# A change to a kernel

A Trainium2 kernel in Tile for eight cores. Each change is traced through the code before it is run; then its result is given, and at the end why.

## The inputs

From the reference program:

~~~python
D_MODEL = 1024
BATCH = 1
SEQ = 1024
DEPTH = 1
EPS = 1e-6
SC_WIDTH = 1024
SC_CONV_WIDTH = 3
SSM_D_INNER = 1024
SSM_HEADDIM = 64
SSM_HEADS = SSM_D_INNER // SSM_HEADDIM
SSM_GROUPS = 4
SSM_HPG = SSM_HEADS // SSM_GROUPS
SSM_STATE = 128
SSM_CONV_WIDTH = 4
SSM_CHUNK = 128
SSM_CONV_DIM = SSM_D_INNER + 2 * SSM_GROUPS * SSM_STATE
GLA_HEADS = 4
GLA_KEY_DIM = D_MODEL // 2
GLA_VAL_DIM = D_MODEL
GLA_HEAD_K = GLA_KEY_DIM // GLA_HEADS
GLA_HEAD_V = GLA_VAL_DIM // GLA_HEADS
GLA_GATE_RANK = 16
GLA_GATE_NORMALIZER = 16.0
GLA_CHUNK = 64
N_BRANCHES = 3
D_FF = 4 * D_MODEL
SPLIT_SIZES = (
    SC_WIDTH, SC_WIDTH, SC_WIDTH,
    SSM_D_INNER, SSM_CONV_DIM, SSM_HEADS,
    GLA_KEY_DIM, GLA_KEY_DIM, GLA_VAL_DIM, GLA_VAL_DIM, GLA_GATE_RANK,
    N_BRANCHES * D_MODEL,
)
IN_WIDTH = 12320
kernel_name = "hybrid_conv_ssd_gla_block"
_drawn_inputs = setup_float32
def setup_float32(seed: int = 0) -> dict:
    key = jax.random.key(0)
    ks = jax.random.split(key, 24)
    f32 = jnp.float32
    def nrm(k, shape, scale):
        return jax.random.normal(k, shape, f32) * scale
    dt0 = jnp.exp(jax.random.uniform(ks[7], (DEPTH, SSM_HEADS), f32, math.log(1e-3), math.log(1e-1)))
    return {
        "x": nrm(ks[0], (BATCH, SEQ, D_MODEL), 1.0),
        "norm_mix_w": 1.0 + nrm(ks[1], (DEPTH, D_MODEL), 0.02),
        "w_in": nrm(ks[2], (DEPTH, D_MODEL, IN_WIDTH), D_MODEL ** -0.5),
        "conv_a_w": nrm(ks[3], (DEPTH, SC_CONV_WIDTH, SC_WIDTH), SC_CONV_WIDTH ** -0.5),
        "w_out_a": nrm(ks[4], (DEPTH, SC_WIDTH, D_MODEL), SC_WIDTH ** -0.5),
        "ssm_conv_w": nrm(ks[5], (DEPTH, SSM_CONV_WIDTH, SSM_CONV_DIM), SSM_CONV_WIDTH ** -0.5),
        "ssm_conv_b": nrm(ks[6], (DEPTH, SSM_CONV_DIM), 0.02),
        "ssm_dt_bias": dt0 + jnp.log(-jnp.expm1(-dt0)),
        "ssm_a_log": jnp.log(jax.random.uniform(ks[8], (DEPTH, SSM_HEADS), f32, 1.0, 16.0)),
        "ssm_d": 1.0 + nrm(ks[9], (DEPTH, SSM_HEADS), 0.1),
        "ssm_norm_w": 1.0 + nrm(ks[10], (DEPTH, SSM_D_INNER), 0.02),
        "w_out_ssm": nrm(ks[11], (DEPTH, SSM_D_INNER, D_MODEL), SSM_D_INNER ** -0.5),
        "gla_w_gk2": nrm(ks[12], (DEPTH, GLA_GATE_RANK, GLA_KEY_DIM), GLA_GATE_RANK ** -0.5),
        "gla_b_gk": nrm(ks[13], (DEPTH, GLA_KEY_DIM), 0.1),
        "gla_norm_w": 1.0 + nrm(ks[14], (DEPTH, GLA_HEAD_V), 0.02),
        "w_out_gla": nrm(ks[15], (DEPTH, GLA_VAL_DIM, D_MODEL), GLA_VAL_DIM ** -0.5),
        "w_o": nrm(ks[16], (DEPTH, D_MODEL, D_MODEL), D_MODEL ** -0.5),
        "norm_mlp_w": 1.0 + nrm(ks[17], (DEPTH, D_MODEL), 0.02),
        "w_mlp_up": nrm(ks[18], (DEPTH, D_MODEL, D_FF), D_MODEL ** -0.5),
        "w_mlp_down": nrm(ks[19], (DEPTH, D_FF, D_MODEL), D_FF ** -0.5),
        "norm_f_w": 1.0 + nrm(ks[20], (D_MODEL,), 0.02),
    }
def setup_float32(seed=0):
    import zlib
    import numpy as np
    out = dict(_drawn_inputs(seed))
    spreads = {}
    factors = {'ssm_conv_b': 4.13,
     'ssm_norm_w': 6.615,
     'gla_b_gk': 4.717,
     'gla_norm_w': 8.0,
     'norm_mlp_w': 3.618,
     'norm_f_w': 2.96}
    for name, (base, spread) in spreads.items():
        noise = np.random.default_rng([zlib.crc32(name.encode()), seed]).standard_normal(out[name].shape)
        drawn = base * np.exp(spread * noise) if base else spread * noise
        out[name] = __import__('jax').numpy.asarray(drawn.astype(out[name].dtype))
    for name, factor in factors.items():
        out[name] = (out[name] * factor).astype(out[name].dtype)
    return out
def setup_inputs():
    return {k: jnp.asarray(v).astype(jnp.bfloat16) for k, v in setup_float32(0).items()}
~~~

## The kernel

This version passes the check below. Parts that the changes do not touch are left out, as marked.

~~~python
from concourse import mybir
import concourse.bass as bass
from concourse.masks import make_identity
from concourse.replica_groups import CoreAddress, get_dma_mask_from_physical, logical_to_physical_core_id
F32, BF = mybir.dt.float32, mybir.dt.bfloat16
AF = mybir.ActivationFunctionType
ALU = mybir.AluOpType
PE = mybir.EngineType.PE
SP = mybir.EngineType.SP
PL = mybir.EngineType.Pool
ALL8 = [list(range(8))]
MC = ("core_a", "core_b", "hbm")
G4 = ("core_b", "hbm")
EPS = 1e-6
OFF_Z, OFF_XS, OFF_B, OFF_C, OFF_DT = 3072, 4096, 5120, 5632, 6144
OFF_Q, OFF_K, OFF_V, OFF_G, OFF_GK, OFF_GATE = 6160, 6672, 7184, 8208, 9232, 9248
def input_shard_spec():
    return {
        "conv_a_w": (None, None, MC),
        "ssm_dt_bias": (None, G4),
        "ssm_a_log": (None, G4),
        "ssm_d": (None, G4),
        "ssm_norm_w": (None, G4),
        "gla_w_gk2": (None, None, G4),
        "gla_b_gk": (None, G4),
    }
def kernel(tc, ins, outs):
    nc = tc.nc
    pid = nc.partition_id()
    w_in = ins["w_in"]
    mm = nc.tensor.matmul
    V, S, P = nc.vector, nc.scalar, nc.gpsimd
    def wcols(start, n):
        return w_in[0, :, bass.ds(start, n)].rearrange("(k p) c -> p k c", p=128)
    with (
        tc.manual_schedule(engines={PE, SP, PL}),
        tc.sbuf_pool(name="long", bufs=1) as L,
    ):
        slot = [L.tile([128, 8, 1024], BF, name="slot%d" % i) for i in range(7)]
        xs, wA = slot[4], slot[5][:, :, 0:384].rearrange("p k (b c) -> p k b c", c=128)
        for j in range(8):
            nc.sync.dma_start(out=xs[:, j, :], in_=ins["x"][0, 128 * j:128 * j + 128, :])
            if j in (1, 2, 3):
                nc.sync.dma_start(out=wA[:, :, j - 1, :], in_=wcols(1024 * (j - 1) + pid * 128, 128))
        vp = L.tile([19, 128], BF, name="vp")
        nc.scalar.dma_start(out=vp[0:8, :], in_=ins["norm_mix_w"][0, :].rearrange("(a b) -> a b", b=128))
        nc.scalar.dma_start(out=vp[8:16, :], in_=ins["norm_mlp_w"][0, :].rearrange("(a b) -> a b", b=128))
        nc.scalar.dma_start(out=vp[16:19, :], in_=ins["conv_a_w"][0, :, :])
        ident = L.tile([128, 128], BF, name="ident")
        make_identity(nc, ident[:])
        neghalf = L.tile([128, 1], F32, name="neghalf")
        P.memset(neghalf[:], -0.5)
        negone = L.tile([128, 1], F32, name="negone")
        P.memset(negone[:], -1.0)
        recvA = L.tile([128, 8, 128], BF, name="recvA")
        recvY = L.tile([128, 8, 2, 128], BF, name="recvY")
        sendY = L.tile([128, 8, 2, 128], BF, name="sendY")
        recvG = L.tile([128, 8, 5, 128], BF, name="recvG")
        VT = L.tile([128, 19], F32, name="VT")
        ob = sendY[:].rearrange("p a b c -> p (a b c)")[:, 0:1024]
        def rstd_of(pool, ms, eps, tag, e=-0.5):
            r = pool.tile([128, 1], F32, name="rs_" + tag)
            P.tensor_scalar(r[:], ms, eps, None, ALU.add)
            P.tensor_tensor(r[:], r[:], (neghalf if e == -0.5 else negone)[:], ALU.pow)
            return r
        def load_rows(t, src, behind=None):
            v = src.rearrange("(k p) c -> p k c", p=128)
            for i in range(2):
                d = nc.sync.dma_start(out=t[:, 4 * i:4 * i + 4, :], in_=v[:, 4 * i:4 * i + 4, :])
                if behind is not None:
                    tc.add_manual_dep(d.ins, behind.ins.name, mybir.DependencyInfo(mybir.DependencyClass.Sync, mybir.DependencyReason.DATA), reason="bulk load behind the exchange")
            return t
        def upw(i):
            return ins["w_mlp_up"][0, :, 1024 * i:1024 * i + 1024]
        def gate(b, c, n):
            if b == 0 and c < 4:
                return recvG[:, c:c + n, 0, :]
            p0 = 16 + 8 * b + c
            return recvG[:].rearrange("p a b c -> p (a b) c")[:, p0:p0 + n, :]
        def body(a, cc):
            with tc.sbuf_pool(name="h", bufs=1) as H:
                hT = H.tile([128, 8, 1024], BF, name="hT")
                body2(a, cc, hT)
        def body2(a, cc, hT):
            acc = hT[:, 0:2, :].rearrange("p a b -> p (a b)").bitcast(F32).rearrange("p (a b) -> p a b", b=128)
            sA, sY, sG = cc.sems
            g = nc.s_assert_within(pid - 4 * a, 0, 3, skip_runtime_bounds_check_because="inside the arm of this half of the cores")
            ng = (1, 5)[a]
            with tc.sbuf_pool(name="s1", bufs=1) as A:
                sendA = A.tile([128, 8, 128], BF, name="sendA")
                sendG = A.tile([128, 8, ng, 128], BF, name="sendG")
                T = lambda n, shape, d=BF: (n, A.tile(shape, d, name=n))
# ... lines 93 to 98 left out
                if a == 0:
                    C = dict(common + [
# ... lines 101 to 112 left out
                else:
                    C = dict(common + [
# ... lines 115 to 130 left out
                (ssm_loads, gla_loads)[a](nc, ins, g, wcols, C)
                woA = load_rows(slot[0], ins["w_out_a"][0])
                woB = load_rows(slot[1], ins["w_out_ssm"][0])
                woC = load_rows(slot[2], ins["w_out_gla"][0])
                wo = load_rows(slot[3], ins["w_o"][0])
                up2 = load_rows(slot[6], upw(2))
                with (
                    tc.sbuf_pool(name="s1w", bufs=2) as W,
                    tc.psum_pool(name="ps0", bufs=2) as Q0,
                ):
                    UA = W.tile([128, 1026], BF, name="UA", bufs=1)
                    diagA = W.tile([128, 3, 128], BF, name="diagA", bufs=1)
                    V.memset(UA[:, 0:2], 0.0)
                    pv = Q0.tile([128, 19], BF, name="pv", bufs=1)
                    nc.tensor.transpose(pv[:], vp[:], ident[0:19, 0:19])
                    V.tensor_copy(VT[:], pv[:])
                    for k in range(3):
                        V.tensor_scalar(diagA[:, k, :], ident[:], VT[:, 16 + k:17 + k], None, ALU.mult)
                    def stageT(j):
                        junk = W.tile([128, 1024], BF, name="junk")
                        ss = W.tile([128, 1], F32, name="ssx")
                        S.activation(junk[:], xs[:, j, :], AF.Square, scale=1.0 / 32, accum_out=ss[:])
                        r = rstd_of(W, ss[:], EPS, "x")
                        dr = W.tile([128, 128], BF, name="dr")
                        V.tensor_scalar(dr[:], ident[:], r[:], None, ALU.mult)
                        pt = Q0.tile([128, 8, 128], F32, name="pt")
                        for k in range(8):
                            mm(pt[:, k, :], lhsT=xs[:, j, 128 * k:128 * k + 128], rhs=dr[:], start=True, stop=True)
                        for q in range(2):
                            V.tensor_tensor(hT[:, 4 * q:4 * q + 4, 128 * j:128 * j + 128], pt[:, 4 * q:4 * q + 4, :], VT[:, 4 * q:4 * q + 4].unsqueeze(2).to_broadcast([128, 4, 128]), ALU.mult)
                    def stageA(j):
                        pa = Q0.tile([128, 3, 128], F32, name="pa")
                        for b in range(3):
                            for k in range(8):
                                mm(pa[:, b, :], lhsT=wA[:, k, b, :], rhs=hT[:, k, 128 * j:128 * j + 128], start=(k == 0), stop=(k == 7))
                        ax = W.tile([128, 2, 128], BF, name="ax")
                        S.copy(ax[:], pa[:, 0:2, :])
                        V.tensor_tensor(UA[:, 2 + 128 * j:130 + 128 * j], pa[:, 2, :], ax[:, 0, :], ALU.mult)
                        return ax
                    def stageA2(j, ax):
                        pu = Q0.tile([128, 128], F32, name="pu", bufs=1)
                        for k in range(3):
                            mm(pu[:], lhsT=diagA[:, k, :], rhs=UA[:, 128 * j + k:128 * j + k + 128], start=(k == 0), stop=(k == 2))
                        V.tensor_tensor(sendA[:, j, :], pu[:], ax[:, 1, :], ALU.mult)
                    stageT(0)
                    stageT(1)
                    early = (ssm_early, gla_early)[a](nc, C, hT, ident, Q0)
                    prev = None
                    for j in range(8):
                        cur = stageA(j)
                        if j in early:
                            early[j]()
                        if j + 2 < 8:
                            stageT(j + 2)
                        if prev is not None:
                            stageA2(j - 1, prev)
                        prev = cur
                    stageA2(7, prev)
                    early[8]()
                up = [load_rows(slot[4 + i], upw(i)) for i in range(2)]
                inc = cc.remote_dma_broadcast_einops(recvA[:], sendA[:], remote_sem=sA, rearrange="R p S f -> S p R f")
                cc.wait_inc(sA, inc, acquire=[recvA[:]])
                def t_out(pool, psum, yn, j, nw):
                    po = psum.tile([128, 2, 128], BF, name="pto", bufs=1)
                    for t in range(2):
                        nc.tensor.transpose(po[:, t, :], yn[:, 128 * t:128 * t + 128], ident[:])
                    for t in range(2):
                        S.activation(sendY[:, j, t, :], po[:, t, :], AF.Copy, scale=nw[:, t:t + 1])
                incs = []
                def send_g():
                    incs.append(cc.remote_dma_broadcast_einops(recvG[:, :, 0:ng, :], sendG[:], remote_sem=sG, rearrange="R p S t f -> S p R t f"))
                pyA = []
                def proj_a(m0, psum, n):
                    for c in range(m0, m0 + n):
                        if c % 4 == 0:
                            pyA.append(psum.tile([128, 4, 128], F32, name="pbig", bufs=2))
                        for k in range(8):
                            mm(pyA[-1][:, c % 4, :], lhsT=woA[:, k, 128 * c:128 * c + 128], rhs=recvA[:, k, :], start=(k == 0), stop=(k == 7))
                def finish(last):
                    inc = cc.remote_dma_broadcast_einops(recvY[:], sendY[:], remote_sem=sY, rearrange="R p S t f -> S p R t f")
                    cc.wait_inc(sY, inc, acquire=[recvY[:]])
                    cc.wait_inc(sG, incs[0], acquire=[recvG[:]])
                    for h in range(2):
                        e = V.scalar_tensor_tensor(acc[:, 4 * h:4 * h + 4, :], gate(0, 4 * h, 4), 1.0, pyA[h][:], ALU.add, ALU.mult)
                        tc.add_manual_dep(e.ins, last.ins.name, mybir.DependencyInfo(mybir.DependencyClass.NoSync, mybir.DependencyReason.DATA), reason="merge behind the last chunk")
                (ssm_arm, gla_arm)[a](tc, nc, g, C, hT, ident, sendY, sendG, rstd_of, t_out, proj_a, send_g, finish)
                sent = cc.last_trigger
            with (
                tc.sbuf_pool(name="row", bufs=1, reuse_waits="tile") as R,
            ):
                slotb = R.tile([128, 8, 1024], BF, name="slotb")
                xown = R.tile([128, 1024], BF, name="xown")
                dx = nc.sync.dma_start(out=xown[:], in_=ins["x"][0, bass.ds(pid * 128, 128), :])
                tc.add_manual_dep(dx.ins, sent.ins.name, mybir.DependencyInfo(mybir.DependencyClass.Sync, mybir.DependencyReason.DATA), reason="load behind the exchange")
                nfb = R.tile([128, 1024], BF, name="nfb")
                nc.sync.dma_start(out=nfb[:], in_=ins["norm_f_w"][:].unsqueeze(0).to_broadcast([128, 1024]))
                mT = R.tile([128, 8, 128], BF, name="mT")
                x1 = R.tile([128, 1024], F32, name="x1")
                with tc.psum_pool(name="psr", bufs=3, reuse_waits="tile") as QR, tc.sbuf_pool(name="roww", bufs=2, reuse_waits="tile") as RW:
                    up.append(up2)
                    up.append(load_rows(slot[0], upw(3), sent))
                    dnw = lambda i: ins["w_mlp_down"][0, 1024 * i:1024 * i + 1024, :]
                    dn = [load_rows(slotb, dnw(0), sent)]
                    for b, (w, rhs) in enumerate((
                        (woB, lambda k: recvY[:, k // 2, k % 2, :]),
                        (woC, lambda k: recvY[:, 4 + k // 2, k % 2, :]),
                    ), 1):
                        n = 4 // b
                        for h in range(2 * b):
                            py = QR.tile([128, n, 128], F32, name="py")
                            for m in range(n):
                                c = 128 * (n * h + m)
                                for k in range(8):
                                    mm(py[:, m, :], lhsT=w[:, k, c:c + 128], rhs=rhs(k), start=(k == 0), stop=(k == 7))
                            hs = slice(n * h, n * h + n)
                            tmp = RW.tile([128, n, 128], F32, name="tmp")
                            V.scalar_tensor_tensor(tmp[:], gate(b, n * h, n), 1.0, py[:], ALU.add, ALU.mult)
                            V.tensor_tensor((mT if b == 2 else acc)[:, hs, :], tmp[:], acc[:, hs, :], ALU.add)
                        dn.append(load_rows(slot[b], dnw(b), sent))
                    dn.append(load_rows(hT, dnw(3), sent))
                    def hpiece(n):
                        pt2 = QR.tile([128, 2, 128], BF, name="pt2", bufs=2)
                        for t in range(2):
                            c = 256 * n + 128 * t
                            nc.tensor.transpose(pt2[:, t, :], x1b[:, c:c + 128], ident[:])
                        V.tensor_tensor(h2T[:, 2 * n:2 * n + 2, :], pt2[:], VT[:, 8 + 2 * n:10 + 2 * n].unsqueeze(2).to_broadcast([128, 2, 128]), ALU.mult)
                    aT = R.tile([128, 32, 128], BF, name="aT")
                    ss2 = R.tile([128, 4], F32, name="ss2")
                    x1b = R.tile([128, 1024], BF, name="x1b")
                    h2T = R.tile([128, 8, 128], BF, name="h2T")
                    def wo_mm(px, n, ks):
                        for k in ks:
                            mm(px[:], lhsT=mT[:, k, :], rhs=wo[:, k, 256 * n:256 * n + 256], start=(k == 0), stop=(k == 7))
                    def wo_out(px, n):
                        ns = slice(256 * n, 256 * n + 256)
                        V.scalar_tensor_tensor(x1[:, ns], px[:], 0.5, xown[:, ns], ALU.mult, ALU.add)
                        S.copy(x1b[:, ns], x1[:, ns])
                    px = [QR.tile([128, 256], F32, name="px", bufs=2) for n in range(2)]
                    for ks in (range(0, 6), range(6, 8)):
                        for n in range(2):
                            wo_mm(px[n], n, ks)
                    wo_out(px[0], 0)
                    wo_out(px[1], 1)
                    for n in (2, 3):
                        p = QR.tile([128, 256], F32, name="px", bufs=2)
                        wo_mm(p, n, range(8))
                        wo_out(p, n)
                        if n == 2:
                            hpiece(0)
                            hpiece(1)
                    hpiece(2)
                    pu0 = QR.tile([128, 4, 128], F32, name="py")
                    def up0(ks):
                        for f in range(4):
                            for k in ks:
                                mm(pu0[:, f, :], lhsT=up[0][:, k, 128 * f:128 * f + 128], rhs=h2T[:, k, :], start=(k == 0 and f == 0), stop=(k == 7 and f == 3))
# ... lines 287 to 289 left out
                    rl = R.tile([128, 4, 128], BF, name="rl0")
                    S.activation(rl[:], pu0[:], AF.Relu)
                    V.tensor_tensor(aT[:, 0:4, :], rl[:], rl[:], ALU.mult)
                    for n in range(4):
                        ns = slice(256 * n, 256 * n + 256)
                        jk = RW.tile([128, 256], BF, name="jk", bufs=1)
                        S.activation(jk[:], x1[:, ns], AF.Square, scale=1.0 / 32, accum_out=ss2[:, n:n + 1])
                    sst = R.tile([128, 1], F32, name="sst")
                    V.reduce_sum(sst[:], ss2[:], mybir.AxisListType.X)
                    r1q = rstd_of(R, sst[:], EPS, "m", -1.0)
                with tc.psum_pool(name="psm", bufs=3, reuse_waits="tile") as QM, tc.sbuf_pool(name="mlpw", bufs=3, reuse_waits="tile") as MW:
                    for f4 in range(1, 8):
                        pu = QM.tile([128, 4, 128], F32, name="pu2")
                        w = up[f4 // 2]
                        for f in range(4):
                            c = 512 * (f4 % 2) + 128 * f
                            for k in range(8):
                                mm(pu[:, f, :], lhsT=w[:, k, c:c + 128], rhs=h2T[:, k, :], start=(k == 0), stop=(k == 7))
                        rl = MW.tile([128, 4, 128], BF, name="rl")
                        S.activation(rl[:], pu[:], AF.Relu)
                        V.tensor_tensor(aT[:, 4 * f4:4 * f4 + 4, :], rl[:], rl[:], ALU.mult)
                    pd = [QM.tile([128, 512], F32, name="pd%d" % n, bufs=1) for n in range(2)]
                    x2 = R.tile([128, 1024], F32, name="x2")
                    pd2 = QM.tile([128, 256], F32, name="pd2", bufs=1)
                    x2w = R.tile([128, 1024], F32, name="x2w")
                    ss3 = R.tile([128, 3], F32, name="ss3")
                    for i, (lo, n) in enumerate(((0, 512), (512, 256), (768, 256))):
                        ns = slice(lo, lo + n)
                        po = (pd[0][:], pd[1][:, 0:256], pd2[:])[i]
                        for kt in range(32):
                            mm(po, lhsT=aT[:, kt, :], rhs=dn[kt // 8][:, kt % 8, ns], start=(kt == 0), stop=(kt == 31))
                        V.scalar_tensor_tensor(x2[:, ns], po, r1q[:], x1[:, ns], ALU.mult, ALU.add)
                        jk = MW.tile([128, 512], BF, name="jk2")
                        S.activation(jk[:, 0:n], x2[:, ns], AF.Square, scale=1.0 / 32, accum_out=ss3[:, i:i + 1])
                        V.tensor_tensor(x2w[:, ns], x2[:, ns], nfb[:, ns], ALU.mult)
                    sst3 = R.tile([128, 1], F32, name="sst3")
                    V.reduce_sum(sst3[:], ss3[:], mybir.AxisListType.X)
                    r3 = rstd_of(R, sst3[:], EPS, "f")
                    V.tensor_scalar(ob[:, 0:640], x2w[:, 0:640], r3[:], None, ALU.mult)
                    S.activation(ob[:, 640:1024], x2w[:, 640:1024], AF.Copy, scale=r3[:])
        with tc.collective(replica_groups=ALL8, shared_outs=[recvA[:], recvY[:], recvG[:]], sems=3) as cc:
            with tc.If(pid < 4) as cmp:
                body(0, cc)
            with cmp.Else():
                body(1, cc)
        og = slot[4]
        with tc.collective(replica_groups=ALL8, shared_outs=[og[:]], sems=1) as cc:
            (recv,) = cc.sems
            for arm in tc.SwitchCoreId([PL], n=128):
                root = arm.logical - arm.logical % 8
                phys = [logical_to_physical_core_id(root + r, 0) for r in range(8)]
                to = CoreAddress.from_physical(phys[0])
                masks = [get_dma_mask_from_physical(p, phys[0]) for p in phys]
                r = arm.logical % 8
                cc.remote_dma(og[:, r, :], ob, remote_sem=recv, pid=to.pnc, routing_id=to.rid, dma_engine_mask=masks[r])
                if r == 0:
                    cc.wait_inc(recv, sum(m.bit_count() for m in masks), acquire=[og[:]])
        nc.sync.dma_start(out=outs[0][0, :, :].rearrange("(r p) f -> p r f", p=128), in_=og[:])
def ssm_loads(nc, ins, g, wcols, C):
    wd, wx, wz, wg, vs, brow, hp = C["w3"], C["w0"], C["w1"], C["w2"], C["vs"], C["brow"], C["hp"]
    ld = nc.sync.dma_start
    ld(out=wd[:, :, 0:4], in_=wcols(g * 4 + OFF_DT, 4))
    for i, n in enumerate(("ssm_dt_bias", "ssm_a_log", "ssm_d")):
        ld(out=hp[:, i, :], in_=ins[n][0:1, :].to_broadcast([128, 4]))
    ld(out=wx[:, :, 0:256], in_=wcols(g * 256 + OFF_XS, 256))
    ld(out=wx[:, :, 256:384], in_=wcols(g * 128 + OFF_B, 128))
    ld(out=wx[:, :, 384:512], in_=wcols(g * 128 + OFF_C, 128))
    cw, cb = ins["ssm_conv_w"], ins["ssm_conv_b"]
    for t, base in enumerate((g * 256, g * 256 + 128, g * 128 + 1024, g * 128 + 1536)):
        ld(out=vs[4 * t:4 * t + 4, :], in_=cw[0, :, bass.ds(base, 128)])
    ld(out=vs[16:18, :], in_=ins["ssm_norm_w"][0, :].rearrange("(a b) -> a b", b=128))
    ld(out=brow[:, 0:256], in_=cb[0:1, bass.ds(g * 256, 256)])
    ld(out=brow[:, 256:384], in_=cb[0:1, bass.ds(g * 128 + 1024, 128)])
    ld(out=brow[:, 384:512], in_=cb[0:1, bass.ds(g * 128 + 1536, 128)])
    ld(out=wz[:], in_=wcols(g * 256 + OFF_Z, 256))
    ld(out=wg[:, :, 0:128], in_=wcols(g * 128 + OFF_GATE, 128))
def gla_loads(nc, ins, h, wcols, C):
    wk, wqk, wv, wg, gk2, vg_ = C["w3"], C["w1"], C["w0"], C["w2"], C["gk2"], C["vs"]
    ld = nc.sync.dma_start
    ld(out=wk[:], in_=wcols(OFF_GK, 16))
    ld(out=gk2[:], in_=ins["gla_w_gk2"][0, :, :])
    ld(out=vg_[0:1, :], in_=ins["gla_b_gk"][0:1, :])
    ld(out=vg_[1:3, :], in_=ins["gla_norm_w"][0, :].rearrange("(a b) -> a b", b=128))
    ld(out=wg[:], in_=wcols(h * 640 + (OFF_GATE + 512), 640))
    ld(out=wqk[:, :, 0:128], in_=wcols(h * 128 + OFF_Q, 128))
    ld(out=wqk[:, :, 128:256], in_=wcols(h * 128 + OFF_K, 128))
    ld(out=wv[:, :, 0:256], in_=wcols(h * 256 + OFF_V, 256))
    ld(out=wv[:, :, 256:512], in_=wcols(h * 256 + OFF_G, 256))
def ssm_early(nc, C, hT, ident, Q0):
    mm = nc.tensor.matmul
    V, S, P = nc.vector, nc.scalar, nc.gpsimd
    P.memset(C["triU"][:], 1.0)
    P.affine_select(out=C["triU"][:], in_=C["triU"][:], compare_op=ALU.is_ge, fill=0.0, base=0, pattern=[[1, 128]], channel_multiplier=-1)
# ... lines 383 to 385 left out
    P.affine_select(out=C["mneg"][:], in_=C["mneg"][:], compare_op=ALU.is_ge, fill=-1e30, base=0, pattern=[[1, 128]], channel_multiplier=-1)
    dv, dt, dta, Aexp, hp, wd = C["dv"], C["dt"], C["dta"], C["Aexp"], C["hp"], C["w3"]
    v84 = lambda t, n=8: t.rearrange("p (j h) -> p j h", h=4)
    bc = lambda t, n: t.unsqueeze(1).to_broadcast([128, n, 4])
    def half(c):
        pd = Q0.tile([128, 16], F32, name="pv", bufs=1)
        for i in range(4):
            j = 4 * c + i
            for k in range(8):
                mm(pd[:, 4 * i:4 * i + 4], lhsT=hT[:, k, 128 * j:128 * j + 128], rhs=wd[:, k, 0:4], start=(k == 0), stop=(k == 7))
        V.tensor_tensor(v84(dv[:, 16 * c:16 * c + 16]), v84(pd[:]), bc(hp[:, 0, :], 4), ALU.add)
    def fin():
        S.activation(dt[:], dv[:], AF.Softplus)
        S.activation(Aexp[:], hp[:, 1, :], AF.Exp)
        V.scalar_tensor_tensor(v84(dta[:]), v84(dt[:]), -1.0, bc(Aexp[:], 8), ALU.mult, ALU.mult)
    return {4: lambda: half(0), 7: lambda: half(1), 8: fin}
def gla_early(nc, C, hT, ident, Q0):
    mm = nc.tensor.matmul
    V, S, P = nc.vector, nc.scalar, nc.gpsimd
    gl, G, gm, es, VG = C["gl"], C["G"], C["gm"], C["es"], C["VG"]
    P.memset(C["mask"][:], 1.0)
    P.affine_select(out=C["mask"][:], in_=C["mask"][:], compare_op=ALU.is_ge, fill=0.0, base=0, pattern=[[1, 128]], channel_multiplier=-1)
    P.memset(C["rst"][:], 1.0)
    P.memset(C["rst"][:, :, 0:1], 0.0)
    def low(c):
        if c == 0:
            pv = Q0.tile([128, 3], BF, name="pv", bufs=1)
            nc.tensor.transpose(pv[:], C["vs"][0:3, :], ident[0:3, 0:3])
            V.tensor_copy(VG[:], pv[:])
            V.tensor_scalar(C["nw"][:], VG[:, 1:3], 0.5, None, ALU.mult)
            V.tensor_scalar(C["nb"][:], VG[:, 0:1], -1.0, None, ALU.mult)
        cs = slice(512 * c, 512 * c + 512)
        p = Q0.tile([16, 512], F32, name="pv", bufs=1)
        for k in range(8):
            mm(p[:], lhsT=C["w3"][:, k, :], rhs=hT[:, k, cs], start=(k == 0), stop=(k == 7))
        S.copy(gl[:, cs], p[:])
    def chain(c):
        cs, c4 = slice(512 * c, 512 * c + 512), slice(4 * c, 4 * c + 4)
        sp = C["sp%d" % c]
        p = Q0.tile([128, 512], F32, name="pv", bufs=1)
        mm(p[:], lhsT=C["gk2"][:], rhs=gl[:, cs], start=True, stop=True)
        S.activation(sp[:], p[:], AF.Softplus, scale=-1.0, bias=C["nb"][:])
        V.tensor_tensor_scan(G[:].rearrange("p a b -> p (a b)"), C["rst"][:].rearrange("p a b -> p (a b)"), sp[:], 0.0, ALU.mult, ALU.add)
        V.tensor_copy(gm[:, 0, c4], G[:, :, 127])
        V.tensor_tensor(gm[:, 1, c4], G[:, :, 127], G[:, :, 63], ALU.subtract)
        V.tensor_copy(gm[:, 2, c4], G[:, :, 63])
        D = sp[:].rearrange("p (a b) -> p a b", b=128)
        V.tensor_tensor(D, G[:], gm[:, 2, c4].unsqueeze(2).to_broadcast([128, 4, 128]), ALU.subtract)
        S.activation(C["Ek"][:, c4, :], D, AF.Exp, scale=1.0 / 16)
        S.activation(C["Eq"][:, c4, :], D, AF.Exp, scale=-1.0 / 16)
        S.activation(es[:, :, c4], gm[:, :, c4], AF.Exp, scale=-1.0 / 16)
    return {4: lambda: low(0), 5: lambda: chain(0), 6: lambda: low(1), 7: lambda: chain(1), 8: lambda: None}
def ssm_arm(tc, nc, g, C, hT, ident, sendY, sendG, rstd_of, t_out, proj_a, send_g, finish):
    mm = nc.tensor.matmul
    V, S, P = nc.vector, nc.scalar, nc.gpsimd
    with (
        tc.sbuf_pool(name="sa", bufs=1, reuse_waits="tile") as A,
        tc.sbuf_pool(name="sw", bufs=2, reuse_waits="tile") as W,
        tc.psum_pool(name="sps", bufs=1, reuse_waits="tile") as Q,
    ):
        wd, wx, wz, wg = C["w3"], C["w0"], C["w1"], C["w2"]
        vs, brow, hp, onesb, mneg, triU, ones = C["vs"], C["brow"], C["hp"], C["onesb"], C["mneg"], C["triU"], C["ones"]
        sel = A.tile([96, 32], BF, name="sel")
        V.tensor_tensor(sel[:], ident[0:96, 0:32], ident[0:96, 32:64], ALU.add)
        V.tensor_tensor(sel[:], sel[:], ident[0:96, 64:96], ALU.add)
        U = A.tile([128, 4, 1027], BF, name="U")
        V.memset(U[:, :, 0:3], 0.0)
        dt, dta = C["dt"], C["dta"]
        st = {}
        Sst = A.tile([128, 256], F32, name="Sst")
        bs = lambda j: slice(128 * j, 128 * j + 128)
        hb = lambda t, j: t[:, 4 * j:4 * j + 4].unsqueeze(2).to_broadcast([128, 4, 64])
        v464 = lambda t: t.rearrange("p (h c) -> p h c", c=64)
        def proj(j):
            px = Q.tile([128, 4, 128], F32, name="pbig", bufs=2)
            for t in range(4):
                for k in range(8):
                    mm(px[:, t, :], lhsT=wx[:, k, bs(t)], rhs=hT[:, k, bs(j)], start=(k == 0), stop=(k == 7))
            S.copy(U[:, :, 3 + 128 * j:131 + 128 * j], px[:])
        def zproj(j):
            pz = Q.tile([128, 256], F32, name="pbig", bufs=2)
            for k in range(8):
                mm(pz[:], lhsT=hT[:, k, bs(j)], rhs=wz[:, k, :], start=(k == 0), stop=(k == 7))
            tz = W.tile([128, 256], BF, name="tz", bufs=1)
            S.activation(tz[:], pz[:], AF.Tanh, scale=0.5)
            sz = W.tile([128, 256], BF, name="sz", bufs=3)
            V.scalar_tensor_tensor(sz[:], tz[:], 1.0, pz[:], ALU.add, ALU.mult)
            st["sz", j] = sz
        def gproj(j):
            pg = Q.tile([128, 128], F32, name="pbig", bufs=2)
            for k in range(8):
                mm(pg[:], lhsT=wg[:, k, 0:128], rhs=hT[:, k, bs(j)], start=(k == 0), stop=(k == 7))
            S.activation(sendG[:, j, 0, :], pg[:], AF.Tanh, scale=0.5)
        def conv(j):
            p1 = Q.tile([128, 384], F32, name="pc1")
# ... lines 481 to 484 left out
            p2 = Q.tile([128, 2, 128], F32, name="pc2")
# ... lines 486 to 489 left out
            t2 = W.tile([128, 2, 128], BF, name="t2", bufs=1)
            S.activation(t2[:], p2[:], AF.Tanh)
            s2 = W.tile([128, 2, 128], BF, name="s2")
            V.scalar_tensor_tensor(s2[:], t2[:], 1.0, p2[:], ALU.add, ALU.mult)
            t1 = W.tile([128, 384], BF, name="t1", bufs=1)
            S.activation(t1[:], p1[:], AF.Tanh)
            s1 = W.tile([128, 384], BF, name="s1")
            V.scalar_tensor_tensor(s1[:], t1[:], 1.0, p1[:], ALU.add, ALU.mult)
            xdt = W.tile([128, 256], BF, name="xdt")
            V.tensor_tensor(v464(xdt[:]), v464(s1[:, 0:256]), hb(dt, j), ALU.mult)
            xde = W.tile([128, 256], BF, name="xde")
            P.tensor_tensor(v464(xde[:]), v464(xdt[:]), hb(de, j), ALU.mult)
            xD = W.tile([128, 256], BF, name="xD")
            P.tensor_tensor(v464(xD[:]), v464(s1[:, 0:256]), hp[:, 2, :].unsqueeze(2).to_broadcast([128, 4, 64]), ALU.mult)
            st["s1", j], st["s2", j], st["xdt", j], st["xde", j], st["xD", j] = s1, s2, xdt, xde, xD
        def seg(j):
            pg = Q.tile([128, 4, 128], F32, name="pseg")
            mm(pg[:], lhsT=ident[:], rhs=mneg[:].unsqueeze(1).to_broadcast([128, 4, 128]), start=True, stop=False)
            mm(pg[:], lhsT=A3N[:], rhs=sel[:, 4 * j:4 * j + 4].unsqueeze(2).to_broadcast([96, 4, 128]), start=False, stop=False)
            for h in range(4):
                mm(pg[:, h, :], lhsT=sel[:, 4 * j + h:4 * j + h + 1].to_broadcast([96, 128]), rhs=A3T[:], start=False, stop=(h == 3))
            E = W.tile([128, 4, 128], BF, name="E")
            S.activation(E[:], pg[:], AF.Exp)
            st["E", j] = E
        def cbm(j):
            pc = Q.tile([128, 128], F32, name="pmisc")
            s2 = st["s2", j]
            mm(pc[:], lhsT=s2[:, 0, :], rhs=s2[:, 1, :], start=True, stop=True)
            M = W.tile([128, 4, 128], BF, name="M")
            V.tensor_tensor(M[:], st["E", j][:], pc[:].unsqueeze(1).to_broadcast([128, 4, 128]), ALU.mult)
            st["M", j] = M
        def ystage(j):
            s1, s2, M, xdt = st["s1", j], st["s2", j], st["M", j], st["xdt", j]
            py = Q.tile([128, 2, 256], F32, name="py")
            if j > 0:
                mm(py[:, 1, :], lhsT=s2[:, 1, :], rhs=st["Sb", j][:], start=True, stop=True)
            mm(py[:, 0, :], lhsT=ident[:], rhs=st["xD", j][:], start=True, stop=False)
            for h in range(4):
                mm(py[:, 0, 64 * h:64 * h + 64], lhsT=M[:, h, :], rhs=xdt[:, 64 * h:64 * h + 64], start=False, stop=(h == 3))
            if j < 7:
                ps = Q.tile([128, 256], F32, name="pmisc")
                mm(ps[:], lhsT=s1[:, 256:384], rhs=st["xde", j][:], start=True, stop=True)
                if j == 0:
                    V.tensor_copy(Sst[:], ps[:])
                else:
                    P.tensor_tensor(v464(Sst[:]), v464(Sst[:]), hb(cd, j), ALU.mult)
                    V.tensor_tensor(Sst[:], Sst[:], ps[:], ALU.add)
                Sb = W.tile([128, 256], BF, name="Sb")
                S.copy(Sb[:], Sst[:])
                st["Sb", j + 1] = Sb
            yz = W.tile([128, 256], F32, name="yz", bufs=1)
            if j > 0:
                V.tensor_tensor(v464(yz[:]), v464(py[:, 1, :]), hb(ea, j), ALU.mult)
                V.tensor_tensor(yz[:], yz[:], py[:, 0, :], ALU.add)
                V.tensor_tensor(yz[:], yz[:], st["sz", j][:], ALU.mult)
            else:
                V.tensor_tensor(yz[:], py[:, 0, :], st["sz", j][:], ALU.mult)
            jk = W.tile([128, 256], BF, name="jk")
            ss = W.tile([128, 1], F32, name="ss")
            S.activation(jk[:], yz[:], AF.Square, scale=1.0 / 16, accum_out=ss[:])
            r = rstd_of(W, ss[:], 4 * EPS, "y")
            yn = W.tile([128, 256], BF, name="yn", bufs=3)
            st["last"] = V.tensor_scalar(yn[:], yz[:], r[:], None, ALU.mult)
            st["yn", j] = yn
        proj(0)
        zproj(0)
        pac = Q.tile([128, 64], F32, name="pmisc")
        mm(pac[:, 0:32], lhsT=triU[:], rhs=dta[:], start=True, stop=True)
        mm(pac[:, 32:64], lhsT=ones[:], rhs=dta[:], start=True, stop=True)
        ac = A.tile([128, 64], F32, name="ac")
        V.tensor_copy(ac[:], pac[:])
        A3 = A.tile([128, 3, 32], BF, name="A3")
        r1 = A.tile([128, 32], F32, name="r1")
# ... lines 563 to 566 left out
        pvs = Q.tile([128, 18], BF, name="pmisc")
        nc.tensor.transpose(pvs[:], vs[:], ident[0:18, 0:18])
        VS = A.tile([128, 18], F32, name="VS")
        V.tensor_copy(VS[:], pvs[:])
        dg = A.tile([128, 4, 4, 128], BF, name="dg")
        for t in range(4):
            for k in range(4):
                c = 4 * t + k
                V.tensor_scalar(dg[:, t, k, :], ident[:], VS[:, c:c + 1], 0.5, ALU.mult, ALU.mult)
        V.tensor_scalar(brow[:], brow[:], 0.5, None, ALU.mult)
        proj(1)
        pa3 = Q.tile([96, 128], BF, name="pmisc")
        nc.tensor.transpose(pa3[:], A3[:].rearrange("p a b -> p (a b)"), ident[:])
        A3T = A.tile([96, 128], BF, name="A3T")
        V.tensor_copy(A3T[:], pa3[:])
        A3N = A.tile([96, 128], BF, name="A3N")
        V.tensor_scalar(A3N[:], pa3[:], -1.0, None, ALU.mult)
        ea = A.tile([128, 32], F32, name="ea")
        S.activation(ea[:], ac[:, 0:32], AF.Exp)
        cd = A.tile([128, 32], F32, name="cd")
        S.activation(cd[:], ac[:, 32:64], AF.Exp)
        de = A.tile([128, 32], F32, name="de")
        V.tensor_tensor(de[:], ac[:, 32:64], ac[:, 0:32], ALU.subtract)
        S.activation(de[:], de[:], AF.Exp)
        for j in range(8):
# ... lines 592 to 594 left out
            elif j == 6:
                gproj(0)
            else:
                gproj(1)
                gproj(2)
# ... lines 600 to 602 left out
            if j < 7:
                zproj(j + 1)
            else:
                gproj(3)
            cbm(j)
# ... lines 608 to 620 left out
def gla_arm(tc, nc, h, C, hT, ident, sendY, sendG, rstd_of, t_out, proj_a, send_g, finish):
    mm = nc.tensor.matmul
    V, S, P = nc.vector, nc.scalar, nc.gpsimd
    with (
        tc.sbuf_pool(name="ga", bufs=1, reuse_waits="tile") as A,
        tc.sbuf_pool(name="gw", bufs=2, reuse_waits="tile") as W,
        tc.psum_pool(name="gps", bufs=1, reuse_waits="tile") as Q,
    ):
        wk, wqk, wv, wg = C["w3"], C["w1"], C["w0"], C["w2"]
        mask = C["mask"]
        scb = []
        for i in range(2):
            t = A.tile([128, 128], BF, name="scb%d" % i)
# ... lines 634 to 637 left out
        Sst = A.tile([128, 256], F32, name="Sg")
        bs = lambda j: slice(128 * j, 128 * j + 128)
        def qk(j):
            p = Q.tile([128, 2, 128], F32, name="pqk")
            for t in range(2):
                for k in range(8):
                    mm(p[:, t, :], lhsT=wqk[:, k, bs(t)], rhs=hT[:, k, bs(j)], start=(k == 0), stop=(k == 7))
            kt = W.tile([128, 128], BF, name="kt")
            V.tensor_tensor(kt[:], p[:, 1, :], Ek[:, j, :], ALU.mult)
            qt = W.tile([128, 128], BF, name="qt")
            V.scalar_tensor_tensor(qt[:], p[:, 0, :], 128.0 ** -0.5, Eq[:, j, :], ALU.mult, ALU.mult)
            st["qt", j], st["kt", j] = qt, kt
        def vg(j, bank="pbig", bufs=2):
            p = Q.tile([128, 512], F32, name=bank, bufs=bufs)
            for k in range(8):
                mm(p[:], lhsT=hT[:, k, bs(j)], rhs=wv[:, k, :], start=(k == 0), stop=(k == 7))
            v = W.tile([128, 256], BF, name="v")
            S.copy(v[:], p[:, 0:256])
            tg = W.tile([128, 256], BF, name="tg")
            S.activation(tg[:], p[:, 256:512], AF.Tanh, scale=0.5)
            sg = W.tile([128, 256], BF, name="sg")
            V.scalar_tensor_tensor(sg[:], tg[:], 1.0, p[:, 256:512], ALU.add, ALU.mult)
            st["v", j], st["sg", j] = v, sg
        def gates(j, bank="pbig", bufs=2):
            p = Q.tile([128, 4, 128], F32, name=bank, bufs=bufs)
            for t in range(4):
                for k in range(8):
                    mm(p[:, t, :], lhsT=wg[:, k, bs(t)], rhs=hT[:, k, bs(j)], start=(k == 0), stop=(k == 7))
            S.activation(sendG[:, j, 0:4, :], p[:], AF.Tanh, scale=0.5)
        def gate5(c):
            p = Q.tile([128, 512], F32, name="pbig", bufs=2)
            for k in range(8):
                mm(p[:], lhsT=wg[:, k, 512:640], rhs=hT[:, k, 512 * c:512 * c + 512], start=(k == 0), stop=(k == 7))
            S.activation(sendG[:, 4 * c:4 * c + 4, 4, :], p[:].rearrange("p (a b) -> p a b", b=128), AF.Tanh, scale=0.5)
        def sc(j):
            qt, kt = st["qt", j], st["kt", j]
            pk = Q.tile([128, 128], BF, name="pmisc")
            nc.tensor.transpose(pk[:], kt[:], ident[:])
            kl = W.tile([128, 128], BF, name="kl")
            V.tensor_copy(kl[:], pk[:])
            st["kl", j] = kl
            p = Q.tile([128, 512], F32, name="psc")
# ... lines 680 to 684 left out
        def ostage(j):
            v = st["v", j]
            po = Q.tile([128, 512], F32, name="po")[:, 0:256]
# ... lines 688 to 690 left out
            if j < 7:
                pkv = Q.tile([128, 512], F32, name="pkv")[:, 0:256]
# ... lines 693 to 695 left out
                else:
                    tmp = W.tile([128, 256], F32, name="tmpk", bufs=1)
                    S.activation(tmp[:], pkv, AF.Copy, scale=es[:, 1, j:j + 1])
                    V.scalar_tensor_tensor(Sst[:], Sst[:], es[:, 0, j:j + 1], tmp[:], ALU.mult, ALU.add)
                Sq = W.tile([128, 256], BF, name="Sq")
                V.tensor_scalar(Sq[:], Sst[:], es[:, 2, j + 1:j + 2], None, ALU.mult)
                st["Sq", j + 1] = Sq
            jk = W.tile([128, 256], BF, name="jkg", bufs=1)
            ss = W.tile([128, 1], F32, name="ssg")
            S.activation(jk[:], po, AF.Square, scale=1.0 / 16, accum_out=ss[:])
            r = rstd_of(W, ss[:], EPS, "o")
            yn = W.tile([128, 256], BF, name="yng", bufs=3)
# ... lines 708 to 733 left out
~~~

## The check

Each version is built for the chip and then run in the instruction-level simulator with its race detector on. The run must end, and the outputs must be finite and agree with the reference within bounds. A version can fail by a data race, a semaphore race, a deadlock, NaN or inf, wrong values, a read of memory that it has not written, or a refusal by the build. The simulator fills memory that was never written with NaN and refuses most reads of bytes that still belong to an earlier tile. Tile gives a tile its slot at its first write; tiles of one tag take their slots in the order in which the code first writes them, while other ready work may be reordered; a deadlock over slots is found when the kernel is built.

## Change 1, to the kernel above

~~~diff
--- before.py
+++ after.py
@@ -57,6 +57,9 @@
         sendY = L.tile([128, 8, 2, 128], BF, name="sendY")
         recvG = L.tile([128, 8, 5, 128], BF, name="recvG")
         VT = L.tile([128, 19], F32, name="VT")
+        rk = L.tile([128, 8], F32, name="rk")
+        ogA = nc.dram_tensor("ogA", [8, 128, 512], BF)
+        ogB = nc.dram_tensor("ogB", [8, 128, 512], BF)
         ob = sendY[:].rearrange("p a b c -> p (a b c)")[:, 0:1024]
         def rstd_of(pool, ms, eps, tag, e=-0.5):
             r = pool.tile([128, 1], F32, name="rs_" + tag)
@@ -83,7 +86,7 @@
                 body2(a, cc, hT)
         def body2(a, cc, hT):
             acc = hT[:, 0:2, :].rearrange("p a b -> p (a b)").bitcast(F32).rearrange("p (a b) -> p a b", b=128)
-            sA, sY, sG = cc.sems
+            sA, sY, sG = cc.sems[0:3]
             g = nc.s_assert_within(pid - 4 * a, 0, 3, skip_runtime_bounds_check_because="inside the arm of this half of the cores")
             ng = (1, 5)[a]
             with tc.sbuf_pool(name="s1", bufs=1) as A:
@@ -260,19 +263,19 @@
                     h2T = R.tile([128, 8, 128], BF, name="h2T")
                     def wo_mm(px, n, ks):
                         for k in ks:
-                            mm(px[:], lhsT=mT[:, k, :], rhs=wo[:, k, 256 * n:256 * n + 256], start=(k == 0), stop=(k == 7))
+                            mm(px, lhsT=mT[:, k, :], rhs=wo[:, k, 256 * n:256 * n + 256], start=(k == 0), stop=(k == 7))
                     def wo_out(px, n):
                         ns = slice(256 * n, 256 * n + 256)
-                        V.scalar_tensor_tensor(x1[:, ns], px[:], 0.5, xown[:, ns], ALU.mult, ALU.add)
+                        V.scalar_tensor_tensor(x1[:, ns], px, 0.5, xown[:, ns], ALU.mult, ALU.add)
                         S.copy(x1b[:, ns], x1[:, ns])
-                    px = [QR.tile([128, 256], F32, name="px", bufs=2) for n in range(2)]
+                    px = [QR.tile([128, 512], F32, name="px", bufs=2)[:, 0:256] for n in range(2)]
                     for ks in (range(0, 6), range(6, 8)):
                         for n in range(2):
                             wo_mm(px[n], n, ks)
                     wo_out(px[0], 0)
                     wo_out(px[1], 1)
                     for n in (2, 3):
-                        p = QR.tile([128, 256], F32, name="px", bufs=2)
+                        p = QR.tile([128, 512], F32, name="px", bufs=2)[:, 0:256]
                         wo_mm(p, n, range(8))
                         wo_out(p, n)
                         if n == 2:
@@ -297,54 +300,68 @@
                     sst = R.tile([128, 1], F32, name="sst")
                     V.reduce_sum(sst[:], ss2[:], mybir.AxisListType.X)
                     r1q = rstd_of(R, sst[:], EPS, "m", -1.0)
-                with tc.psum_pool(name="psm", bufs=3, reuse_waits="tile") as QM, tc.sbuf_pool(name="mlpw", bufs=3, reuse_waits="tile") as MW:
                     for f4 in range(1, 8):
-                        pu = QM.tile([128, 4, 128], F32, name="pu2")
+                        pu = QR.tile([128, 4, 128], F32, name="py")
                         w = up[f4 // 2]
                         for f in range(4):
                             c = 512 * (f4 % 2) + 128 * f
                             for k in range(8):
                                 mm(pu[:, f, :], lhsT=w[:, k, c:c + 128], rhs=h2T[:, k, :], start=(k == 0), stop=(k == 7))
-                        rl = MW.tile([128, 4, 128], BF, name="rl")
+                        rl = RW.tile([128, 4, 128], BF, name="rl", bufs=3)
                         S.activation(rl[:], pu[:], AF.Relu)
                         V.tensor_tensor(aT[:, 4 * f4:4 * f4 + 4, :], rl[:], rl[:], ALU.mult)
-                    pd = [QM.tile([128, 512], F32, name="pd%d" % n, bufs=1) for n in range(2)]
                     x2 = R.tile([128, 1024], F32, name="x2")
-                    pd2 = QM.tile([128, 256], F32, name="pd2", bufs=1)
-                    x2w = R.tile([128, 1024], F32, name="x2w")
-                    ss3 = R.tile([128, 3], F32, name="ss3")
+                    x2w = R.tile([128, 512], F32, name="x2w")
+                    ss3 = R.tile([128, 4], F32, name="ss3")
+                    P.memset(ss3[:, 3:4], EPS)
                     for i, (lo, n) in enumerate(((0, 512), (512, 256), (768, 256))):
                         ns = slice(lo, lo + n)
-                        po = (pd[0][:], pd[1][:, 0:256], pd2[:])[i]
+                        po = QR.tile([128, 512], F32, name="px", bufs=2)[:, 0:n]
                         for kt in range(32):
                             mm(po, lhsT=aT[:, kt, :], rhs=dn[kt // 8][:, kt % 8, ns], start=(kt == 0), stop=(kt == 31))
                         V.scalar_tensor_tensor(x2[:, ns], po, r1q[:], x1[:, ns], ALU.mult, ALU.add)
-                        jk = MW.tile([128, 512], BF, name="jk2")
+                        jk = RW.tile([128, 512], BF, name="jk2")
                         S.activation(jk[:, 0:n], x2[:, ns], AF.Square, scale=1.0 / 32, accum_out=ss3[:, i:i + 1])
-                        V.tensor_tensor(x2w[:, ns], x2[:, ns], nfb[:, ns], ALU.mult)
-                    sst3 = R.tile([128, 1], F32, name="sst3")
-                    V.reduce_sum(sst3[:], ss3[:], mybir.AxisListType.X)
-                    r3 = rstd_of(R, sst3[:], EPS, "f")
-                    V.tensor_scalar(ob[:, 0:640], x2w[:, 0:640], r3[:], None, ALU.mult)
-                    S.activation(ob[:, 640:1024], x2w[:, 640:1024], AF.Copy, scale=r3[:])
-        with tc.collective(replica_groups=ALL8, shared_outs=[recvA[:], recvY[:], recvG[:]], sems=3) as cc:
-            with tc.If(pid < 4) as cmp:
-                body(0, cc)
-            with cmp.Else():
-                body(1, cc)
-        og = slot[4]
-        with tc.collective(replica_groups=ALL8, shared_outs=[og[:]], sems=1) as cc:
-            (recv,) = cc.sems
+                        if i == 0:
+                            V.tensor_tensor(ob[:, 0:512], x2[:, ns], nfb[:, ns], ALU.mult)
+                            to_rank0(cc, cc.sems[3], lambda r: ogA[r], ob[:, 0:512], ogA[:])
+                        else:
+                            V.tensor_tensor(x2w[:, lo - 512:lo - 512 + n], x2[:, ns], nfb[:, ns], ALU.mult)
+                    r3 = R.tile([128, 1], F32, name="r3")
+                    V.reduce_sum(r3[:], ss3[:], mybir.AxisListType.X)
+                    P.tensor_tensor(r3[:], r3[:], neghalf[:], ALU.pow)
+                    V.tensor_scalar(ob[:, 512:832], x2w[:, 0:320], r3[:], None, ALU.mult)
+                    S.activation(ob[:, 832:1024], x2w[:, 320:512], AF.Copy, scale=r3[:])
+                    to_rank0(cc, cc.sems[4], lambda r: rk[:, r:r + 1], r3[:], rk[:])
+                    to_rank0(cc, cc.sems[5], lambda r: ogB[r], ob[:, 512:1024], ogB[:])
+                    if a == 0:
+                        sa = slot[4][:, :, 0:512]
+                        ov = outs[0][0, :, :].rearrange("(r p) f -> p r f", p=128)
+                        for q in range(2):
+                            nc.sync.dma_start(out=sa[:, 4 * q:4 * q + 4, :], in_=ogA[4 * q:4 * q + 4].rearrange("r p f -> p r f"))
+                        for r in range(8):
+                            if r % 3 == 2:
+                                S.activation(sa[:, r, :], sa[:, r, :], AF.Copy, scale=rk[:, r:r + 1])
+                            else:
+                                V.tensor_scalar(sa[:, r, :], sa[:, r, :], rk[:, r:r + 1], None, ALU.mult)
+                        for q in range(2):
+                            nc.sync.dma_start(out=ov[:, 4 * q:4 * q + 4, 0:512], in_=sa[:, 4 * q:4 * q + 4, :])
+                        nc.sync.dma_start(out=outs[0][0, :, 512:1024].rearrange("(r p) f -> r p f", p=128), in_=ogB[:])
+        def to_rank0(cc, sem, dst, src, whole):
             for arm in tc.SwitchCoreId([PL], n=128):
                 root = arm.logical - arm.logical % 8
                 phys = [logical_to_physical_core_id(root + r, 0) for r in range(8)]
                 to = CoreAddress.from_physical(phys[0])
                 masks = [get_dma_mask_from_physical(p, phys[0]) for p in phys]
                 r = arm.logical % 8
-                cc.remote_dma(og[:, r, :], ob, remote_sem=recv, pid=to.pnc, routing_id=to.rid, dma_engine_mask=masks[r])
+                cc.remote_dma(dst(r), src, remote_sem=sem, pid=to.pnc, routing_id=to.rid, dma_engine_mask=masks[r])
                 if r == 0:
-                    cc.wait_inc(recv, sum(m.bit_count() for m in masks), acquire=[og[:]])
-        nc.sync.dma_start(out=outs[0][0, :, :].rearrange("(r p) f -> p r f", p=128), in_=og[:])
+                    cc.wait_inc(sem, sum(m.bit_count() for m in masks), acquire=[whole])
+        with tc.collective(replica_groups=ALL8, shared_outs=[recvA[:], recvY[:], recvG[:], ogA[:], ogB[:], rk[:]], sems=6) as cc:
+            with tc.If(pid < 4) as cmp:
+                body(0, cc)
+            with cmp.Else():
+                body(1, cc)
 def ssm_loads(nc, ins, g, wcols, C):
     wd, wx, wz, wg, vs, brow, hp = C["w3"], C["w0"], C["w1"], C["w2"], C["vs"], C["brow"], C["hp"]
     ld = nc.sync.dma_start
~~~

### Trace

1. Hunks in order.
 - New `rk` [128,8] F32 in pool `L`; new DRAM tensors `ogA`, `ogB` [8,128,512] BF.
 - `cc.sems[0:3]` of six semaphores.
 - `px` tiles become [128,512], sliced to 256 columns; `mm` and V take the slice.
 - Pools `psm` and `mlpw` are gone. `pu` uses tag `py`, `rl` and `jk2` move to `RW`, and the three down products use tag `px`.
 - `x2w` shrinks to 512 columns. `ss3` has four columns, the last set to EPS.
 - Columns 0:512 go out unscaled on `sems[3]`, `r3` on `sems[4]`, and columns 512:1024 scaled on `sems[5]`.
 - Under `if a == 0`, `ogA` is loaded into `slot[4]`, scaled by `rk` and stored; `ogB` is copied to the output.
 - The second collective on `og` is removed; the first has six semaphores and six shared outputs.

2. PSUM. `psr` holds `py` x3, `pt2` x2 and `px` x2, which is 7 banks of 8. A `px` tile is 2048 bytes, one bank. Its first writes run n=0, 1, 2, 3, then i=0, 1, 2. The i=0 tile takes the slot of n=2, whose reader `wo_out` comes earlier in the code. The i=2 tile takes the i=0 slot after its `scalar_tensor_tensor`. Tag `py` serves `pu0` and then seven `pu` tiles, each read by a Relu before reuse. All of these are F32 within one bank, and each group starts at k=0 or kt=0. No slot cycle appears.

3. SBUF, in bytes with 32-byte rounding.
 - `L`: 114688 slots, 512 for vp and ident, 64 for the two scalars, 2048+4096+4096+10240 exchange buffers, 96 VT, 32 rk, giving 135872.
 - `hT`: 16384.
 - `R`: 16384 slotb, 6144 for xown, nfb and mT, 4096 x1, 8192 aT, 4096 for x1b and h2T, 1024 rl0, 4096 x2, 2048 x2w, 160 small tiles, giving 46240.
 - `RW`: 4096 tmp, 512 jk, 3072 rl, 2048 jk2, giving 9728.
 - The sum is 208224. The Trainium skill's SBUF page leaves about 208 KiB, so about 4,600 remain with these four pools open.

4. Arithmetic. For i=1, `lo - 512` is 0, and columns 0:256 of `x2w` are written. For i=2 it is 256, and 256:512 are written. V reads 0:320 into `ob` 512:832 and S reads 320:512 into 832:1024, so coverage is exact. `reduce_sum` over four columns gives the mean square plus EPS, and the Pool power with `neghalf` gives the reciprocal root. The first half is rounded to bf16 before scaling and again after, a small extra error. `P.memset` and the Pool power touch SBUF only, which is legal.

5. Does `ob[:,0:512]` overwrite `sendY` while the broadcast still reads it? `ob` is a view of the same tile, so the V write conflicts with a tracked source read. The second write covers 512:1024, disjoint from the columns that the first remote send reads. `x2w` and `r3` are written once per use; `r3` is summed by V, rewritten by Pool, then read by V, S and the DMA, all through one tile.

6. Semaphores. Each new exchange has its own semaphore. The wait value is the sum of the bit counts of all eight masks, so every sender, rank 0 included, must land. No other increment targets semaphores 3, 4 and 5. An early completion of one exchange cannot satisfy another's wait.

7. Deadlock? Rank 0's Pool stops at the `sems[3]` wait during i=0. Other ranks send without waiting there, and their i=0 work needs nothing from rank 0 after the `recvY`/`recvG` exchange. Rank 0's own send is before its wait. The `ss3` memset and `r1q` on Pool precede the wait in the code. PE and V continue to i=1 and i=2, and Pool then computes `r3`. The order `sems[3]`, `sems[4]`, `sems[5]` is the same on every rank. No cycle.

8. Could a fast rank write into busy memory on rank 0? The removed collective guarded `slot[4]`, which had held `up[0]`. The new destinations `ogA`, `ogB` and `rk` have no earlier occupant or reader and are listed in the opening collective's `shared_outs`. `slot[4]` now receives only a local DMA, and its earlier reads by the `up[0]` matmuls are tile accesses that the load must follow. That closes.

9. Local reads on rank 0. The sync loads of `ogA` follow `wait_inc(... acquire=[ogA[:]])`; V and S read `rk` after its acquire; the `ogB` copy follows its acquire. The in-place scalings use identical input and output patterns. With r=0..7, S takes r=2 and 5 and V takes the rest. The two stores read whole four-row groups of the same tile after scaling. Rank 0 gets complete data.

10. Which cores execute those reads? The guard is `if a == 0`, and `a == 0` is the arm `tc.If(pid < 4)`. Cores 0, 1, 2 and 3 therefore run it. For core 1, who writes `ogA`, `rk` and `ogB`? In `to_rank0`, `to = CoreAddress.from_physical(phys[0])`, so every destination is on rank 0. Core 1 sends `ogA[1]` to rank 0 and nothing to itself, and `if r == 0` gives it no wait. No printed line memsets `rk` or stores to `ogA` locally.

11. Following core 1: `sa[:, 0:4, :]` is loaded from its own unwritten `ogA`; then `V.tensor_scalar(sa[:, 0, :], ..., rk[:, 0:1], ...)` takes its unwritten `rk` as scalar. Both hold the NaN fill, so the product is NaN and is stored in core 1's output. Cores 2 and 3 do the same. Did the earlier code read such bytes on other cores? It read `og = slot[4]`, which on every core had been filled by `load_rows(slot[4], upw(0))`, so those bytes were finite though meaningless. The new names lose that cover.

12. Weighing. Space, banks, semaphores and rank 0's arithmetic close. The remaining fault does not depend on the schedule: cores 1 to 3 compute with never-written `rk` and `ogA`. It would show as NaN on the way or in those cores' outputs, with a refused unwritten read as the nearby alternative. If only rank 0's values counted, the result would be right, and that leaves real room for a pass. The forecast is NaN.

Verdict before the run: it produces NaN or inf (chance of passing: 40 in 100).

### Result

The version produced NaN or inf.

~~~text
concourse.bass_interp.WorkerFailure: Worker process crashed during simulation: 2 (exit code 1), 3 (exit code 1), 4 (exit code 1)
Worker 2 raised bass_rust.NonfiniteError: ogA has 262144 nan elements, 100%
(The other workers' errors are in this exception's `raised`, and on stderr.)
~~~

## Trying a fix

Steps 10 and 11 found it. The 262144 elements are 4 x 128 x 512, one `ogA[4*q:4*q+4]` load; workers 2, 3, 4 fit cores 1 to 3 counted from one. The tail under `if a == 0` needs a runtime guard admitting only rank 0, which covers `rk` and `ogB` too.

~~~diff
--- before.py
+++ after.py
@@ -336,16 +336,17 @@
                     to_rank0(cc, cc.sems[5], lambda r: ogB[r], ob[:, 512:1024], ogB[:])
                     if a == 0:
-                        sa = slot[4][:, :, 0:512]
-                        ov = outs[0][0, :, :].rearrange("(r p) f -> p r f", p=128)
-                        for q in range(2):
-                            nc.sync.dma_start(out=sa[:, 4 * q:4 * q + 4, :], in_=ogA[4 * q:4 * q + 4].rearrange("r p f -> p r f"))
-                        for r in range(8):
-                            if r % 3 == 2:
-                                S.activation(sa[:, r, :], sa[:, r, :], AF.Copy, scale=rk[:, r:r + 1])
-                            else:
-                                V.tensor_scalar(sa[:, r, :], sa[:, r, :], rk[:, r:r + 1], None, ALU.mult)
-                        for q in range(2):
-                            nc.sync.dma_start(out=ov[:, 4 * q:4 * q + 4, 0:512], in_=sa[:, 4 * q:4 * q + 4, :])
-                        nc.sync.dma_start(out=outs[0][0, :, 512:1024].rearrange("(r p) f -> r p f", p=128), in_=ogB[:])
+                        with tc.If(pid < 1):
+                            sa = slot[4][:, :, 0:512]
+                            ov = outs[0][0, :, :].rearrange("(r p) f -> p r f", p=128)
+                            for q in range(2):
+                                nc.sync.dma_start(out=sa[:, 4 * q:4 * q + 4, :], in_=ogA[4 * q:4 * q + 4].rearrange("r p f -> p r f"))
+                            for r in range(8):
+                                if r % 3 == 2:
+                                    S.activation(sa[:, r, :], sa[:, r, :], AF.Copy, scale=rk[:, r:r + 1])
+                                else:
+                                    V.tensor_scalar(sa[:, r, :], sa[:, r, :], rk[:, r:r + 1], None, ALU.mult)
+                            for q in range(2):
+                                nc.sync.dma_start(out=ov[:, 4 * q:4 * q + 4, 0:512], in_=sa[:, 4 * q:4 * q + 4, :])
+                            nc.sync.dma_start(out=outs[0][0, :, 512:1024].rearrange("(r p) f -> r p f", p=128), in_=ogB[:])
         def to_rank0(cc, sem, dst, src, whole):
             for arm in tc.SwitchCoreId([PL], n=128):
~~~

Cores 1 to 3 now skip every read of `ogA`, `rk` and `ogB`, as cores 4 to 7 already do, while rank 0 keeps its loads, waits and stores. All sends stay outside the new guard, so every awaited count still arrives. No storage is added. The risks are the nested branch inside the arm, an output check that wants finite values from every core, and a second fault on rank 0 that the crash hid. Chance of passing: 72 in 100.

The patched version passed the check.

The run confirms that the nested `tc.If(pid < 1)` builds and that no second fault was hidden; the patched version was not run on a chip. The patch cures the fault, since cores 1 to 3 no longer execute the reads. The scheduler now treats the branch as one unit and does not interleave its instructions with those outside. No other printed place needs mending.

## Why change 1 failed

The rule is the check's NaN fill together with the destination named in the code: `CoreAddress.from_physical(phys[0])` makes rank 0 the only receiver, while `if a == 0` is a Python test that admits the whole arm `tc.If(pid < 4)`.

The starting kernel also stored `og` on every core. There `og = slot[4]` held finite weights from `load_rows(slot[4], upw(0))`, which protected it from the check, although the other cores' outputs were already meaningless.

On a chip only the checker objects: rank 0 receives all its data, and the other three cores copy leftover bytes into their own outputs, as meaningless as before.

The trace in hindsight. The forecast was right. Step 10 decided it, finding cores 0 to 3 under the guard and every send bound for rank 0.

Step 7 is false in "Rank 0's Pool stops at the `sems[3]` wait": `cc.wait_inc` by default executes nothing and holds no engine; later accesses to the acquired buffer wait for the count.

Step 11 is false in "the product is NaN and is stored in core 1's output": the run ended at the four-row load, before a product or store.

The result settles step 12's doubt between NaN and a refused unwritten read: it was reported as NaN. The byte total of step 3 recounts to 208224, leaving about 4,600 with those four pools open.

To carry over. When a gather to one core moves from a buffer that every core had filled to new buffers, check which cores run the code that reads them. A Python test on the arm index here admits four cores, while only rank 0 is ever written.
